# A change to a kernel

A Trainium2 kernel in Tile. Each change is traced through the code before it is run; then its result is given, and at the end why.

## The inputs

From the reference program:

~~~python
D_MODEL = 1024
BATCH = 1
SEQ = 1024
DEPTH = 1
DEC_BATCH = 8
DEC_SEQ = 1
PAST_LEN = 1024
PAGE_SIZE = 128
HEAD_DIM = 64
N_HEADS_A = D_MODEL // 128
N_KV_A = N_HEADS_A // 4
GROUP_A = N_HEADS_A // N_KV_A
CMP_BLK = 32
CMP_STRIDE = 16
SLC_BLK = 64
N_SEL = 16
WINDOW = 512
Q_BLOCK = 128
C_CONV = D_MODEL // 2
CONV_W = 31
N_MEM = 256
N_HEADS_M = 4
D_FF = ((8 * D_MODEL // 3 + 127) // 128) * 128
FFN_CONV_W = 3
ROPE_THETA = 500000.0
ROPE_DIM = HEAD_DIM // 4
EPS = 1e-6
BIG = 1e9
N_ROW_COMP = 4
Q_A_COLS = N_HEADS_A * HEAD_DIM
KV_A_COLS = 3 * 2 * N_KV_A * HEAD_DIM
GATE_A_COLS = 3 * N_HEADS_A
GLU_COLS = 2 * C_CONV
Q_M_COLS = N_HEADS_M * HEAD_DIM
MERGE_COLS = 3 * D_MODEL
IN_COLS = Q_A_COLS + KV_A_COLS + GATE_A_COLS + GLU_COLS + Q_M_COLS + MERGE_COLS
kernel_name = 'nsa_conformer_memory_hybrid_step'
~~~

The reference program's inputs, by name, type and shape:

~~~text
x_prompt: float32 [1, 1024, 1024]
x_sample: float32 [8, 1, 1024]
cache_nsa: float32 [1, 80, 128, 4, 2, 64]
cache_win: float32 [1, 8, 512, 2, 2, 64]
cache_conv: float32 [1, 8, 30, 512]
cache_ffn: float32 [1, 8, 2, 2816]
cache_mem: float32 [1, 8, 256, 2, 4, 64]
page_table: int32 [8, 8]
mem_prompt: float32 [1, 256, 1024]
norm_attn: float32 [1, 1024]
w_in: float32 [1, 1024, 5656]
q_norm: float32 [1, 64]
k_norm: float32 [1, 3, 64]
cmp_pe: float32 [1, 2, 32, 64]
w_cmp: float32 [1, 2, 32, 64, 64]
w_o_nsa: float32 [1, 512, 1024]
conv_w: float32 [1, 31, 512]
conv_b: float32 [1, 512]
conv_ln_g: float32 [1, 512]
conv_ln_b: float32 [1, 512]
w_o_conv: float32 [1, 512, 1024]
norm_mem: float32 [1, 1024]
w_mem_kv: float32 [1, 1024, 512]
mq_norm: float32 [1, 64]
mk_norm: float32 [1, 64]
w_o_mem: float32 [1, 256, 1024]
w_out: float32 [1, 1024, 1024]
norm_ffn: float32 [1, 1024]
w_ffn_up: float32 [1, 1024, 5632]
ffn_conv_w: float32 [1, 3, 2816]
ffn_conv_b: float32 [1, 2816]
w_ffn_down: float32 [1, 2816, 1024]
~~~

## The kernel

This version passes the check below. Parts that the changes do not touch are left out, as marked.

~~~python
import math
from contextlib import ExitStack
import concourse.bass as bass
import concourse.tile as tile
from concourse import mybir
F = mybir.dt.float32
R = mybir.dt.float32r
I32 = mybir.dt.int32
AF = mybir.ActivationFunctionType
OP = mybir.AluOpType
AX = mybir.AxisListType
PSUM = bass.MemoryType.PSUM
DRAM = bass.MemoryType.DRAM
T = 1032
TS = 1024
NB = 8
TW = 344
TH = 516
TP_ = 258
EPS = 1e-6
BIGM = 1e30
TINY = 1.17549435e-38
ROPE_SHUF = [(i + 8) % 16 if i < 16 else i for i in range(32)]
VEC = {}
# ... lines 25 to 29 left out
NVEC = _off
W_Q, W_KV, W_A, W_B, W_QM, W_GM = 0, 4, 10, 14, 18, 20
# ... lines 32 to 35 left out
class Plan:
    LAT = {("PE", "ACT"): 200, ("PE", "DVE"): 290, ("ACT", "DVE"): 150, ("ACT", "PE"): 280, ("DVE", "PE"): 260,
           ("DVE", "ACT"): 180, ("POOL", "PE"): 240, ("ACT", "ACT"): 150, ("DVE", "DVE"): 125, ("POOL", "POOL"): 100,
           ("PE", "PE"): 0}
    def __init__(self):
        self.on, self.opt, self.prio, self.count = False, False, None, 0
        self.acc, self.new, self.wait, self.free, self.done = {}, [], {}, {}, []
    @staticmethod
    def is_ap(x):
        return hasattr(x, "tensor") and hasattr(x, "ap")
    def box(self, x):
        t, ap, off = x.tensor, x.ap, x.offset
        if bass.MemoryType.DRAM in str(x.space):
            return t.name, (0, 1, off, off + 1 + sum((n - 1) * abs(s) for s, n in ap)), None
        if t.name not in self.at:
            return t.name, (0, 128, 0, 512), None
        s0 = ap[0][0]
        start, end = self.at[t.name]
        p, f = off // s0, start + off % s0
        return "sbuf", (p, p + ap[0][1], f, f + 1 + sum((n - 1) * abs(s) for s, n in ap[1:])), (start, end, t.name)
    def touch(self, o, name, box, tile, write):
        t = tile if tile else (box[2], box[3], name)
        for part in range(t[0] // 512, (t[1] - 1) // 512 + 1):
            l = self.acc.setdefault((name, part), [])
            for b, q, w, u in l:
                if (write or w) and q is not o:
                    if u[2] == t[2]:
                        hit = b[0] < box[1] and box[0] < b[1] and b[2] < box[3] and box[2] < b[3]
                    else:
                        hit = u[0] < t[1] and t[0] < u[1]
                    if hit:
                        o.deps[q] = o.deps.get(q, False) or (w and not write)
            if write:
                l[:] = [e for e in l if not (box[0] <= e[0][0] and e[0][1] <= box[1] and
                                             (box[2] <= e[3][0] and e[3][1] <= box[3] if e[3][2] != t[2] else
                                              box[2] <= e[0][2] and e[0][3] <= box[3]))]
            l.append((box, o, write, t))
    def record(self, eng, method, f, a, k):
# ... lines 74 to 90 left out
        if eng == "PE":
            self.touch(o, "group " + a[0].tensor.name, (0, 1, 0, 1), None, k.get("start", True))
        if method == "activation" and a[2] not in (AF.Copy, AF.Square):
            self.touch(o, "table", (0, 1, 0, 1), None, False)
        o.ns, o.lat = self.cost(eng, method, a, k, outs, ins)
# ... lines 96 to 98 left out
    def record_any(self, forms):
        o, outs, ins = self.record(*forms[0])
        o.alts = {}
        for eng, method, f, a, k in forms:
            o.alts[eng] = ((lambda f=f, a=a, k=k: f(*a, **k)),) + self.cost(eng, method, a, k, outs, ins)
    def table(self, eng, fn):
        o = Op()
        o.eng, o.fn, o.n, o.opt, o.prio, o.deps, o.ns, o.lat, o.alts = eng, fn, self.count, False, self.count, {}, 1300.0, 0, None
        self.count += 1
        self.touch(o, "table", (0, 1, 0, 1), None, True)
        self.new.append(o)
    @staticmethod
    def cost(eng, method, a, k, outs, ins):
        def size(x):
            return math.prod(x.shape[1:])
        n = max([size(x) for x in outs + ins if Plan.is_ap(x) and bass.MemoryType.DRAM not in str(x.space)] or [0])
        psum = any(bass.MemoryType.PSUM in str(x.space) for x in ins)
        aps = sum(1 for x in ins if size(x) == 1 and n > 1)
        if "dma" in method:
            x = outs[0]
# ... lines 119 to 125 left out
        if eng == "POOL":
            return (2.1 * n + 150.0 if method == "tensor_tensor" else 0.8333 * n + 161.0 + 83.0 * aps), 0
        two = method in ("tensor_copy", "tensor_scalar", "memset") and not psum
        return (0.52 if two else 1.0417) * n + 69.0 + 61.0 * aps, 0
    def flush(self):
# ... lines 131 to 163 left out
    def enter(self, o):
        o.ready = {e: max([self.after(q, e, raw) for q, raw in o.deps.items()] or [0.0]) for e in (o.alts or (o.eng,))}
        for e in o.ready:
            self.wait.setdefault(e, []).append(o)
    def first(self, e, o):
        end = max(self.free.get(e, 0.0), o.ready[e]) + o.alts[e][1]
        for x in o.alts:
            if x != e:
                t = max(self.free.get(x, 0.0), o.ready[x])
                t += sum(q.alts[x][1] if q.alts else q.ns for q in self.wait[x]
                         if q is not o and (q.prio, q.n) < (o.prio, o.n) and q.ready[x] <= t)
                if t + o.alts[x][1] < end:
                    return False
        return True
    def after(self, q, e, raw):
        if q.eng == e and not raw:
            return q.end
        return q.end + q.lat + self.LAT.get((q.eng, e), 200)
class Engine:
    def __init__(self, plan, name, eng):
        self._p, self._n, self._e = plan, name, eng
    def __getattr__(self, method):
        f = getattr(self._e, method)
        if not self._p.on:
            return f
        return lambda *a, **k: self._p.record(self._n, method, f, a, k)
class Arena:
    def __init__(self, nc, words, table):
        self.nc, self.table, self.live, self.count, self.at, self.twin = nc, table, {}, 0, {}, {}
        self.base = -(-nc.sbuf_base // 32) * 32
        nc.alloc_sbuf_tensor("slab", [128, words], F)
    def tensor(self, name, shape, dtype, word):
        self.count += 1
        x = self.nc.alloc_sbuf_tensor_at(f"{name}_{self.count}", list(shape), dtype, offset=self.base + 4 * word).ap()
        self.at[x.tensor.name] = (word, word + math.prod(shape[1:]))
        return x
    def plain(self, x):
        if x.tensor.name not in self.twin:
            self.twin[x.tensor.name] = self.tensor("plain", x.shape, F, self.at[x.tensor.name][0])
        return self.twin[x.tensor.name]
class Scope:
    def __init__(self, arena, name):
        self.arena, self.name, self.tiles, self.turn = arena, name, {}, {}
        self.at, self.end = arena.table[name]
        self.start = self.at
        for n, x in arena.live.items():
            assert self.end <= x.start or x.end <= self.start, (name, n)
        arena.live[name] = self
    def tile(self, shape, dtype, name, bufs=1):
        l = self.tiles.setdefault(name, [])
        i = self.turn.get(name, -1) + 1
        self.turn[name] = i
        if i < bufs:
            n = math.prod(shape[1:])
            s = self.at
            self.at += -(-n // 8) * 8
            assert self.at <= self.end, (self.name, self.at - self.start)
            x = self.arena.tensor(name, shape, dtype, s)
            l.append(x)
        return l[i % min(bufs, len(l))]
    def close(self):
        del self.arena.live[self.name]
class Banks:
    def __init__(self, pool):
        self.all = [pool.tile([128, 512], F, name=f"bank{i}") for i in range(8)]
        self.turn = {}
    def use(self, **names):
        self.names = {k: [self.all[i] for i in v] for k, v in names.items()}
    def __call__(self, name):
        i = self.turn.get(name, -1) + 1
        self.turn[name] = i
        return self.names[name][i % len(self.names[name])]
def drain(g):
    for _ in g:
        pass
def body(tc, d):
    nc = tc.nc
    top = ExitStack()
    with top:
        pass
        _body(tc, nc, d, top)
GM0, GM1 = 0, 19
E0, LL = ('a', 'vp'), 'pp'
GQ = 'a'
VH, VL = 'p', 'v'
KB, PB, SB, HB, JB, LA = 2, 2, 3, 3, 2, 2
TP, VP = 2, 1
BK, BQ = 'av', 'aav'
PF = (0, 4, 1)
PW, OB = 2, 2
SK = 1
MB = 3
W4, PG, PFB, QL, KL, PHB = ("p", "p"), "a", 2, "v", "v", 4
WORDS = 53200
_REL = {"bp": (25344, 2072), "vm": (24320, 1024), "gp": (13080, 6768), "gp2": (0, 7928), "ap": (19848, 4472), "mp": (0, 8320),
        "x0": (0, 12680), "kcp": (20296, 2304), "kc": (0, 19488), "dq": (22600, 2744), "kd": (9712, 10584), "ke": (0, 21312),
        "q4": (0, 27400), "e1": (0, 20640), "ep": (20640, 3784), "gp5": (20640, 3784)}
LAY = {"cp": (0, 1496), "rp": (1496, 6616), "rw": (6616, 8152), "fs": (6616, 8152), "xb": (28792, 37048), "xt": (8152, 24664),
# ... lines 262 to 267 left out
FP, GSB, OTB, CVP = 0.0, 3, 4, 8e5
AH, BP = 2.5, 4.0
SLK = {'PE': 30.0, 'ACT': 60.0, 'DVE': 60.0, 'POOL': 60.0, 'SP': 60.0}
GP = (2, 5, 8, 11, 14, 17, 20)
HE, LE, UPL, DNL = "ap", "vp", 3, 8
ORD = (7, 6, 5, 4, 3, 2, 1, 0)
RB, RW, TB, VB, KH = 3, 3, 2, 2, 'p'
def _body(tc, nc, d, top):
    dp = top.enter_context(tc.tile_pool(name="dp", bufs=1, space=DRAM))
# ... lines 277 to 279 left out
    bank = Banks(top.enter_context(tc.tile_pool(name="psum", bufs=1, space=PSUM)))
# ... lines 281 to 284 left out
    ET = mybir.EngineType
    MANUAL = {ET.PE, ET.Activation, ET.DVE, ET.Pool}
    plan.on = True
    def table(name):
        plan.table("ACT", lambda: tc.keep_in_program_order(nc.scalar.preload_act_table_set(name)))
    def hi(e, out, in_, scale=None):
        if e == "a":
            act.activation(out, in_, AF.Copy, scale=1.0 if scale is None else scale)
        elif e == "p":
            pool.tensor_scalar(out, in_, 1.0 if scale is None else scale, 0.0, op0=OP.mult, op1=OP.add)
        elif scale is None:
            vec.tensor_copy(out, in_)
        else:
            vec.tensor_scalar(out, in_, scale, None, op0=OP.mult)
    def lo(e, out, in_, h):
        (vec if e == "v" else pool).tensor_tensor(out, in_, h.bitcast(F), op=OP.subtract)
    def either(*forms):
        plan.record_any([(e._n, m, getattr(e._e, m), a, k) for e, m, a, k in forms])
    def hi_(out, in_, engines="ap"):
        f = {"a": (act, "activation", (out, in_, AF.Copy), dict(scale=1.0)),
             "p": (pool, "tensor_scalar", (out, in_, 1.0, 0.0), dict(op0=OP.mult, op1=OP.add)),
             "v": (vec, "tensor_copy", (out, in_), {})}
        either(*[f[e] for e in engines])
    def two_(out, x, y, op, engines="vp"):
        either(*[({"v": vec, "p": pool}[e], "tensor_tensor", (out, x, y), dict(op=op)) for e in engines])
    def lo_(out, in_, h, engines="vp"):
        two_(out, in_, h.bitcast(F), OP.subtract, engines)
    def split_(h, l, x):
        hi_(h, x, HE)
        lo_(l, x, h, LE)
    def halves2(z, x, f):
        act.activation(z, f, AF.Copy, scale=V("hs"))
        vec.scalar_tensor_tensor(x, f, V("hm"), z.bitcast(F), OP.mult, OP.add)
    ident = cp.tile([128, 128], F, name="ident")
    vt = cp.tile([128, NVEC], F, name="vt")
    ones_f = cp.tile([128, 128], F, name="ones_f")
    bd_f = cp.tile([128, 128], F, name="bd_f")
    ones = cp.tile([128, 128], R, name="ones")
    bd = cp.tile([128, 128], R, name="bd")
# ... lines 324 to 329 left out
    def V(n, i=0):
        return vt[:, VEC[n] + i:VEC[n] + i + 1]
    specs = []
    def add_chunk(ap, n):
        ids = []
        for k0 in range(0, n, 4):
            m = min(4, n - k0)
            ids.append((len(specs), k0, m))
            specs.append((ap[:, k0:k0 + m], m))
        return ids
    LEAD = 3
    ws = {"dma": 0, "split": 0, "engines": E0, "lead": LEAD}
    wt_tiles, w_tiles = {}, {}
    def w_dma(i):
        ap, n = specs[i]
        t = rw.tile([128, 4, 128], F, name="wt", bufs=3)
        keep = plan.prio
        if plan.opt:
            plan.prio = ws.get("prio", 5e5)
        sp.dma_start(t[:, :n], ap)
        plan.prio = keep
        wt_tiles[i] = t
    def w_split(i):
# ... lines 353 to 357 left out
        h = rp.tile([128, 4, 128], R, name="wh", bufs=5)
        l = rp.tile([128, 4, 128], R, name="wl", bufs=5)
# ... lines 360 to 364 left out
    def w_get(i):
        while ws["split"] < min(i + ws["lead"], len(specs)):
            while ws["dma"] < min(ws["split"] + 3, len(specs)):
                w_dma(ws["dma"])
                ws["dma"] += 1
            w_split(ws["split"])
            ws["split"] += 1
        while ws["dma"] < min(ws["split"] + 3, len(specs)):
            w_dma(ws["dma"])
            ws["dma"] += 1
        assert ws["split"] - i <= 5
        return w_tiles[i]
    def mm3(ps, wh, wl, xh, xl, start, stop, **k):
        pe.matmul(ps, wh, xh, start=start, stop=False, **k)
        pe.matmul(ps, wh, xl, start=False, stop=False, **k)
        pe.matmul(ps, wl, xh, start=False, stop=stop, **k)
# ... lines 381 to 397 left out
    def rstd(ss, c, y0, ty, n):
        p = ss.shape[0]
        act.activation(y0, ss, AF.Ln, scale=c, bias=EPS)
        act.activation(y0, y0, AF.Exp, scale=-0.5)
        vec.scalar_tensor_tensor(ty, ss, EPS / c, y0, OP.add, OP.mult)
        vec.scalar_tensor_tensor(ty, ty, -0.5 * c, y0, OP.mult, OP.mult)
        vec.scalar_tensor_tensor(ty, ty, 1.5, y0, OP.add, OP.mult)
    hpool, ap_, xp_ = Scope(arena, "hpool"), Scope(arena, "ap"), Scope(arena, "x0")
    H = [(hpool.tile([128, 8, TW], R, name=f"hh{t}"), hpool.tile([128, 8, TW], R, name=f"hl{t}")) for t in range(3)]
    smp = hpool.tile([128, 10, NB], F, name="smp")
    qD = dp.tile([4, 128, T], F, name="qD")
    kvD = dp.tile([6, 128, T], F, name="kvD")
    qmD = dp.tile([2, 128, T], F, name="qmD")
    kmD = dp.tile([2, 128, 256], F, name="kmD")
    cnD = dp.tile([4, 128, T], F, name="cnD")
    omD = dp.tile([2, 128, T], F, name="omD")
    gaD = dp.tile([24, T], F, name="gaD")
    gmD = dp.tile([24, 128, T], F, name="gmD")
    xD = dp.tile([2, 8, 128, TH], F, name="xD")
    gD = dp.tile([22, 128, T], F, name="gD")
# ... lines 418 to 421 left out
    def src(n):
        s = n.rstrip("0123456789")
        m = int(n[len(s):])
        if s == "mem":
            return d.wmem[m]
        return d.w_in[{"a": W_A, "b": W_B, "qm": W_QM, "q": W_Q, "kv": W_KV, "gm": W_GM}[s] + m]
# ... lines 428 to 431 left out
    mh = xp_.tile([128, 8, 256], R, name="mh")
    ml = xp_.tile([128, 8, 256], R, name="ml")
    nrm = xp_.tile([128, 12, 3], F, name="nrm")
# ... lines 435 to 437 left out
    def load_n(t):
        x = xp_.tile([128, 3, 1024], F, name="xn", bufs=2)
        for i, (o, n) in enumerate(tiles[:3 if t < 3 else 2]):
            sp.dma_start(x[:n, i], d.xN[t * TW + o:t * TW + o + n] if t < 3 else d.memN[o:o + n])
        xns[t] = x
# ... lines 443 to 450 left out
    def head_norm1(z, n, dim=128):
        sq = ap_.tile([128, TW], F, name="sq", bufs=3)
        sh = ap_.tile([128, TW], R, name="sqh", bufs=3)
        sl = ap_.tile([128, TW], R, name="sql", bufs=3)
        act.activation(sq[:dim, :n], z, AF.Square)
        hi("p", sh[:dim, :n], sq[:dim, :n])
        lo("p", sl[:dim, :n], sq[:dim, :n], sh[:dim, :n])
        return sh, sl
    def head_norm2(z, n, shl, gain, out, dim=128):
        ss = bank("nn")
        pe.matmul(ss[:dim, :n], bd[:dim, :dim], shl[0][:dim, :n], start=True, stop=False)
        pe.matmul(ss[:dim, :n], bd[:dim, :dim], shl[1][:dim, :n], start=False, stop=True)
        y0 = ap_.tile([128, TW], F, name="y0", bufs=2)
        ty = ap_.tile([128, TW], F, name="ty", bufs=2)
        rstd(ss[:dim, :n], 1.0 / 64, y0[:dim, :n], ty[:dim, :n], n)
        vec.scalar_tensor_tensor(out, z, gain, ty[:dim, :n], OP.mult, OP.mult)
    def norm_in(t, gain, hh, hl):
# ... lines 468 to 470 left out
        for i, (o, n) in enumerate(ts):
            junk = xp_.tile([128, 1024], F, name="junk")
# ... lines 473 to 491 left out
    omT = bp.tile([128, 2, T], F, name="omT")
    vm = Scope(arena, "vm")
    VM = vm.tile([128, 2, 4, 128], R, name="VM")
    def memory():
        for m in range(4):
            ps = bank("pj")
            drain(unit(chunks["mem%d" % m], ps[:, :256], lambda k: (mh[:, k], ml[:, k]), range(8)))
            z = xp_.tile([128, TW], F, name="zm", bufs=4)
# ... lines 500 to 515 left out
    G = gp.tile([128, 4, 30 + T], F, name="G")
    CV = [gp.tile([128, T], F, name="CV")] + [G[:, c, 30:30 + T] for c in range(3)]
    cst = gp.tile([128, 4, NB, 31], F, name="cst")
    cstp = [gp.tile([128, NB, 31], F, name=f"cstp{i}") for i in range(2)]
# ... lines 520 to 534 left out
    def tok(t):
        return slice(t * TW, (t + 1) * TW)
    cfs = {}
    def cf(n):
        if n not in cfs:
            cfs[n] = gp2.tile([128, T], F, name="cf", bufs=2)
        return cfs[n]
    qg = cp.tile([128, 2], F, name="qg")
# ... lines 543 to 545 left out
    def post(n, t, ps):
# ... lines 547 to 551 left out
        if s == "b":
            sg = gp2.tile([128, TW], F, name="zS", bufs=4)
# ... lines 554 to 560 left out
        if s in ("q", "qm") or n in ("kv2", "kv4"):
            z = gp2.tile([128, TW], F, name="zS", bufs=4)
# ... lines 563 to 565 left out
            def second():
# ... lines 567 to 569 left out
                else:
                    head_norm2(z, TW, shl, gain, z)
                    sw = gp2.tile([128, TW], F, name="sw", bufs=2)
# ... lines 573 to 591 left out
            def second():
                if m in (3, 5):
                    vec.tensor_copy(smp[:, 6 if m == 3 else 7], o[:, TS:T])
                    sp.dma_start(kvD[1 if m == 3 else 3], o)
                    sp.dma_start(d.o_rows[3] if m == 3 else d.o_win[1], o)
                else:
                    sp.dma_start(d.o_rows[m], o)
                    sp.dma_start(kvD[4 + m], o)
            return second
        if s == "gm":
            o = hpool.tile([128, TW], F, name="gst", bufs=GSB)
# ... lines 603 to 609 left out
    def flush():
        while later:
            later.pop(0)()
    def project(names, touter=False):
        seq = [(n, t) for t in range(3) for n in names] if touter else [(n, t) for n in names for t in range(3)]
        for n, t in seq:
            ps = bank("pj")
            for c in unit(chunks[n], ps[:, :TW], lambda k: (H[t][0][:, k], H[t][1][:, k]), range(8)):
# ... lines 618 to 631 left out
    ropeC = gp2.tile([128, T], F, name="ropeC")
    ropeS = gp2.tile([128, T], F, name="ropeS")
# ... lines 634 to 637 left out
    gaw = gp2.tile([128, 8, 24], F, name="gaw")
    sp.dma_start(gaw, d.wga)
    gah = gp2.tile([128, 8, 64], R, name="gah")
# ... lines 641 to 643 left out
    gat = gp2.tile([32, T], F, name="gat")
    for t in range(3):
# ... lines 646 to 649 left out
        z = gp2.tile([128, TW], F, name="zS", bufs=4)
# ... lines 651 to 659 left out
    oS = cp.tile([128, NB, 8], F, name="oS")
    mp = Scope(arena, "mp")
    def mem_attention():
        K1 = mp.tile([128, 4, 256], R, name="k1m")
        K2 = mp.tile([128, 4, 256], R, name="k2m")
        KD = arena.plain(K2)
# ... lines 666 to 671 left out
        def load_q(h):
            q = mp.tile([128, T], R, name="qsm", bufs=2)
            for r in range(2):
                sp.dma_start(arena.plain(q)[r * 64:(r + 1) * 64], qmD[h // 2, (h % 2) * 64:(h % 2 + 1) * 64])
            Qs[h] = q
        def stack(h):
            s_ = Qs[h]
            for c in range(3):
                halves2(mp.tile([128, TW], R, name="qz", bufs=1), s_[:, tok(c)], arena.plain(s_)[:, tok(c)])
# ... lines 681 to 685 left out
        def scores(h, ip):
            S = bank("S")
            stt = mp.tile([128, 8], F, name="mst", bufs=3)
            Pm = mp.tile([128, 2, 256], F, name="mP", bufs=MB)
# ... lines 690 to 701 left out
        def values(h, ip):
# ... lines 703 to 707 left out
            ph = mp.tile([128, 512], R, name="mph", bufs=2)
            pl = mp.tile([128, 512], R, name="mpl", bufs=2)
# ... lines 710 to 716 left out
            z = mp.tile([64, 256], F, name="mz", bufs=1)
            act.activation(z, pv[64:128, :256], AF.Copy)
            vec.tensor_tensor(omT[(h % 2) * 64:(h % 2 + 1) * 64, h // 2, ip * 256:(ip + 1) * 256], pv[0:64, :256], z, op=OP.add)
            yield 450.0
        seq = [(h, ip) for h in range(4) for ip in range(4)]
        scores(*seq[0])
        yield 450.0
        for n, (h, ip) in enumerate(seq):
            if ip == 1 and h + 1 < 4:
                stack(h + 1)
            if ip == 3 and h + 2 < 4:
                load_q(h + 2)
            if n + 1 < len(seq):
                scores(*seq[n + 1])
                yield 450.0
            yield from values(h, ip)
    def conv_norm():
        sp.dma_start(d.o_convs, cst)
        for t in range(3):
            ss = bank("nn")
            for c in range(4):
                z = CV[c][:, tok(t)]
                sh = ap_.tile([128, TW], R, name="sqh", bufs=3)
                sl = ap_.tile([128, TW], R, name="sql", bufs=3)
# ... lines 741 to 752 left out
            y0 = ap_.tile([128, TW], F, name="y0", bufs=2)
            ty = ap_.tile([128, TW], F, name="ty", bufs=2)
# ... lines 755 to 766 left out
    KCF = VCF = None
    kcb = cp.tile([64, 4], F, name="kcb")
    idx = hpool.tile([128, NB], I32, name="idx")
    def page_index():
        p1 = bp.tile([128, NB], I32, name="pt1")
        sp.dma_start(p1, d.pt)
        vec.tensor_scalar(idx, p1, 16.0, V("pm"), op0=OP.mult, op1=OP.add)
    def gather(out, src_, b):
        pool.indirect_dma_start(out=out.rearrange("p r c -> p (r c)"), out_offset=None, in_=src_, in_offset=bass.IndirectOffsetOnAxis(ap=idx[:, b:b + 1], axis=0))
    def compress():
        kp = Scope(arena, "kc")
        wch, wcl, rtp = [], [], []
        for c in range(2):
            w = kp.tile([128, 8, 128], F, name="wcf", bufs=1)
            sp.dma_start(w, d.wcmp[c])
            h = kp.tile([128, 8, 128], R, name=f"wch{c}")
            l = kp.tile([128, 8, 128], R, name=f"wcl{c}")
# ... lines 784 to 787 left out
            rf = kp.tile([128, TS], F, name="rf", bufs=1)
            sp.dma_start(rf, kvD[4 + c, :, 0:TS])
            rtp.append((kp.tile([128, 8, 256], R, name=f"rth{c}"), kp.tile([128, 8, 256], R, name=f"rtl{c}")))
            for par in range(2):
                for g in range(2):
# ... lines 793 to 795 left out
                    z = kp.tile([128, 64, 8], F, name="rfz", bufs=1)
                    act.activation(z[par * 64:(par + 1) * 64], i_, AF.Copy)
                    lo("v", ll, z[par * 64:(par + 1) * 64], hh)
            pq = kp.tile([128, 8, 2], F, name="pq", bufs=2)
# ... lines 800 to 803 left out
        def load(b):
            r = kp.tile([128, 8, 256], F, name="raw", bufs=2)
            gather(r, d.cnc, b)
            raw[b] = r
# ... lines 808 to 810 left out
        def ymm(c, rh, rl, n):
            Y = bank("sm")
            for l in range(8):
                mm3(Y[:, :n], wch[c][:, l], wcl[c][:, l], rh[:, l, :n], rl[:, l, :n], l == 0, l == 7)
            return Y
        def comb(Y, ng, dst, c):
            z = kp.tile([64, 4, 64], F, name="cz", bufs=2)
            act.activation(z[:, :ng], Y[64:128, :ng * 64].rearrange("p (s n) -> p s n", n=64), AF.Copy)
            vec.scalar_tensor_tensor(dst[:, :, 0:63], Y[0:64, :ng * 64].rearrange("p (s n) -> p s n", n=64)[:, :, 0:63],
                                     kcb[:, c:c + 1], z[:, :ng, 1:64], OP.add, OP.add)
        for c in range(2):
            vec.memset((KCF, VCF)[c], 0.0)
            Y = ymm(c, rtp[c][0], rtp[c][1], 130)
# ... lines 824 to 827 left out
        for pair in range(4):
            RT = [(kp.tile([128, 8, 256], R, name=f"rth{c}"), kp.tile([128, 8, 256], R, name=f"rtl{c}")) for c in range(2)]
# ... lines 830 to 846 left out
            for c in range(2):
                Y = ymm(c, RT[c][0], RT[c][1], 256)
# ... lines 849 to 851 left out
    K12c = cp.tile([128, 2, 2, 64], R, name="K12c")
    VCP = cp.tile([64, 2, 128], R, name="VCP")
    dqs = _D0()
    def decode_prep():
        dq = sc["dq"] = Scope(arena, "dq")
        Qb = (dq.tile([128, 512], R, name="qbh"), dq.tile([128, 512], R, name="qbl"))
        Qa = (dq.tile([128, 64], R, name="qah"), dq.tile([128, 64], R, name="qal"))
        Qm = (dq.tile([128, 2, 256], R, name="qmh"), dq.tile([128, 2, 256], R, name="qml"))
        kn = (dq.tile([128, 2, 8], R, name="knh"), dq.tile([128, 2, 8], R, name="knl"))
        vn = dq.tile([8, 2, 2, 128], R, name="vn")
        mk = dq.tile([64, 16], F, name="mk")
        g64 = dq.tile([64, 3], F, name="g64")
        dqs.Qb, dqs.Qa, dqs.Qm, dqs.kn, dqs.vn, dqs.mk, dqs.g64 = Qb, Qa, Qm, kn, vn, mk, g64
        kp = Scope(arena, "kd")
        KC = (kp.tile([128, NB, 64], R, name="kch"), kp.tile([128, NB, 64], R, name="kcl"))
        VC = (kp.tile([64, NB, 128], R, name="vch"), kp.tile([64, NB, 128], R, name="vcl"))
        sh = kp.tile([128, 10, 8], R, name="smh")
        sl = kp.tile([128, 10, 8], R, name="sml")
# ... lines 870 to 894 left out
        nat = kp.tile([8, 3, 128], F, name="nat")
# ... lines 896 to 905 left out
        rc = kp.tile([64, 2, 64], F, name="rc")
        sp.dma_start(rc, d.rc)
        kf = KCF.rearrange("p s n -> p (s n)")
        for i in range(4):
            z = kf[:, i * 288:(i + 1) * 288]
            sq = kp.tile([64, 288], F, name="ksq", bufs=2)
            s0 = kp.tile([64, 288], R, name="ks0", bufs=2)
            s1 = kp.tile([64, 288], R, name="ks1", bufs=2)
# ... lines 914 to 919 left out
            y0 = kp.tile([64, 288], F, name="ky0", bufs=2)
            ty = kp.tile([64, 288], F, name="kty", bufs=2)
# ... lines 922 to 924 left out
        sw = kp.tile([64, 18, 64], F, name="ksw")
# ... lines 926 to 929 left out
        kh = kp.tile([64, 18, 64], R, name="kch_")
        kl = kp.tile([64, 18, 64], R, name="kcl_")
# ... lines 932 to 955 left out
        S = bank("S")
# ... lines 957 to 959 left out
        cm = kp.tile([64, 64], F, name="cm")
        sp.dma_start(cm, d.cm64)
        ix = kp.tile([64, 14], F, name="ix")
        sp.dma_start(ix, d.ix14)
        bd4 = kp.tile([64, 64], F, name="bd4")
        sp.dma_start(bd4, d.bd4)
        Pc = kp.tile([64, 64], F, name="Pc")
        st = kp.tile([64, 8], F, name="cst_")
# ... lines 968 to 971 left out
        pc = kp.tile([64, 64], F, name="pc")
# ... lines 973 to 981 left out
        imp = kp.tile([64, 14], F, name="imp")
        e = kp.tile([64, 14], F, name="ime")
# ... lines 984 to 990 left out
        pt2 = kp.tile([64, NB, 16], R, name="cpt")
# ... lines 992 to 998 left out
        z = kp.tile([128, NB, 8], F, name="oz")
# ... lines 1000 to 1005 left out
    def decode():
        Qb, Qa, Qm, kn, vn, mk, g64 = dqs.Qb, dqs.Qa, dqs.Qm, dqs.kn, dqs.vn, dqs.mk, dqs.g64
        kp = Scope(arena, "ke")
        mn = kp.tile([64, 8], F, name="mn")
        sp.dma_start(mn, d.mn)
        sel = kp.tile([16, 12], F, name="sel")
        sp.dma_start(sel, d.sel)
        zero = kp.tile([64, 1], F, name="zero3")
        vec.memset(zero, 0.0)
        raw = {}
        def load(kv, b):
            rs = kp.tile([128, 8, 128], F, name="rs", bufs=RB)
            gather(rs, (d.cnk, d.cnv)[kv], b)
            rw = kp.tile([128, 512], F, name="rw", bufs=RW)
            rm = kp.tile([128, 2, 256], F, name="rm", bufs=RW)
            if kv == 0:
                sp.dma_start(rw, d.cwk[b])
                sp.dma_start(rm, d.cmk[b])
            else:
                sp.dma_start(rw.rearrange("p (t c) -> p t c", c=128), d.cw[b, :, 128:256].rearrange("(t p) c -> p t c", p=128))
                sp.dma_start(rm, d.cmv[b].rearrange("(t p) c -> p t c", p=128))
            raw[kv, b] = (rs, rw, rm)
        todo = [(kv, b) for kv in range(2) for b in range(NB)]
        def load_next():
            if todo:
                load(*todo.pop(0))
# ... lines 1032 to 1034 left out
        st = kp.tile([64, 16], F, name="dst")
        Sb = kp.tile([64, 1552], F, name="Sb")
# ... lines 1037 to 1041 left out
        S = [bank("S"), bank("S"),
             bank("nn")]
        Sm = bank("sm")
        for b in range(NB):
            rs, rw, rm = raw.pop((0, b))
            for n, src_ in enumerate((rs[:, 0:4], rs[:, 4:8], rw, rm.rearrange("p c n -> p (c n)"))):
                kh = kp.tile([128, 512], R, name="kth", bufs=TB)
                kl = kp.tile([128, 512], R, name="ktl", bufs=TB)
# ... lines 1050 to 1059 left out
                else:
                    for c in range(2):
                        q2 = [Qm[x][:, c, b * 32:(b + 1) * 32] for x in range(2)]
                        mm3(Sm[0:32, 0:256], q2[0], q2[1], kh[:, c * 256:(c + 1) * 256], kl[:, c * 256:(c + 1) * 256],
                            b == 0 and c == 0, b == NB - 1 and c == 1)
                yield 650.0
            load_next()
        Pm = kp.tile([32, 256], F, name="dPm")
        mke = kp.tile([64, 128], F, name="mke")
# ... lines 1069 to 1089 left out
        P = kp.tile([128, 12, NB, 16], R, name="dP")
        Pn = kp.tile([8, 2, NB, 16], R, name="dPn")
        P2 = kp.tile([128, 2, NB, 8], R, name="dP2")
        def halves(o, i_, n):
            hi("a", o[..., 0:n], i_)
            lo("v", o[..., n:2 * n], i_, o[..., 0:n])
# ... lines 1096 to 1113 left out
        for b in range(NB):
            rs, rw, rm = raw.pop((1, b))
            vS = kp.tile([128, 12, 2, 128], R, name="vS", bufs=VB)
            vM = kp.tile([128, 2, 2, 256], R, name="vM", bufs=VB)
# ... lines 1118 to 1130 left out
            zs = kp.tile([16, 2, 128], F, name="zs", bufs=2)
            zm = kp.tile([8, 2, 2, 128], F, name="zm", bufs=1)
# ... lines 1133 to 1149 left out
    def side():
# ... lines 1151 to 1162 left out
        KCF = kcp.tile([64, 18, 64], F, name="KCF")
        VCF = kcp.tile([64, 18, 64], F, name="VCF")
# ... lines 1165 to 1169 left out
    def gates(m):
        drain(project(["gm%d" % m]))
    drain(side())
    bp.close()
    oD = dp.tile([4, 128, T], F, name="oD")
    q4 = Scope(arena, "q4")
    zero = q4.tile([128, 1], F, name="zero")
    vec.memset(zero, 0.0)
    mw = q4.tile([128, 640], F, name="mw")
    mc = q4.tile([128, 8, 64], F, name="mc")
    sp.dma_start(mw, d.mw)
    sp.dma_start(mc, d.mc)
    GT = q4.tile([128, 8, 24], F, name="GT")
    VN, KK, QS = {}, {}, {}
    bank.use(**B4)
    def load4():
        return q4.tile([128, 2, 1024], F, name="Ps", bufs=PB)
    def build_k(g, bi):
        kk = q4.tile([128, 2, TS], R, name="KK", bufs=2)
        f = arena.plain(kk)[:, 1]
        for r in range(2):
            sp.dma_start(f[r * 64:(r + 1) * 64], kvD[2 * bi, g * 64:(g + 1) * 64, 0:TS])
        for c in range(2):
            w = slice(c * 512, (c + 1) * 512)
            hi("a", kk[:, 0, w], f[:, w])
            lo("v", kk[:, 1, w], f[:, w], kk[:, 0, w])
        KK[g, bi] = kk
    def build_q(g, hp):
        qs = q4.tile([128, 2, TS], R, name="QS", bufs=2)
        for j in range(2):
            h = 4 * g + 2 * hp + j
            f = arena.plain(qs)[:, j]
            for r in range(2):
                sp.dma_start(f[r * 64:(r + 1) * 64], qD[h // 2, (h % 2) * 64:(h % 2 + 1) * 64, 0:TS])
            for c in range(4):
                halves2(q4.tile([128, 256], R, name="qz"), qs[:, j, c * 256:(c + 1) * 256], f[:, c * 256:(c + 1) * 256])
        QS[g, hp] = qs
    def build_g():
        gaf = load4()[:, 0]
        sp.dma_start(gaf[0:24], gaD[:, 0:TS])
        tr = bank("PT")
        for i in range(8):
            pe.transpose(tr[:, i * 24:(i + 1) * 24], gaf[0:24, i * 128:(i + 1) * 128], ident[0:24, 0:24])
        act.activation(GT, tr[:, 0:192].rearrange("p (i c) -> p i c", c=24), AF.Copy)
    def build_v(bi):
        f = load4()[:, 0]
        sp.dma_start(f, kvD[1 + 2 * bi, :, 0:TS])
        for g in range(2):
            VN[g, bi] = q4.tile([128, 8, 128], R, name=f"VN{g}{bi}")
# ... lines 1219 to 1227 left out
    def unit4(g, i, hp, br):
# ... lines 1229 to 1232 left out
        P = q4.tile([128, 2, 1024 if br == "s" else 704], F, name="P" + br, bufs=2)
        st = q4.tile([128, 24], F, name="st", bufs=6)
# ... lines 1235 to 1237 left out
        for hh in range(2):
            q = qs[:, hh, i * 128:(i + 1) * 128]
            pieces = [(0, n)] if n <= 512 else [(0, n - 512), (n - 512, 512)]
            for x, (c, m) in enumerate(pieces):
                S = bank("S")
# ... lines 1243 to 1253 left out
        if br == "w":
            S = bank("S")
# ... lines 1256 to 1264 left out
        vec.reciprocal(st[:, 8:8 + ns], st[:, 4:4 + ns])
        if br == "w" and i == 0:
            vec.tensor_scalar(st[:, 10:12], st[:, 10:12], V("vd"), None, op0=OP.mult)
        c = (8 if br == "s" else 16) + h
# ... lines 1269 to 1281 left out
        for x, grp in enumerate(groups):
            tr = bank("PT")
            ph = q4.tile([128, 512], R, name="ph", bufs=PHB)
            pl = q4.tile([128, 512], R, name="pl", bufs=PHB)
# ... lines 1286 to 1291 left out
            ng[0] += 1
            if PG[ng[0] % len(PG)] == "p" and w == 128:
                pf = P[:, :, grp[0] * 128:(grp[-1] + 1) * 128].rearrange("p h (y k) -> p y h k", k=128)
                u_, h_, l_ = [z[:, :m].rearrange("p (y h k) -> p y h k", h=2, k=128) for z in (tr, ph, pl)]
# ... lines 1296 to 1301 left out
            for y, kt in enumerate(grp):
                v = VCP[:, g] if kt == "c" else VN[g, bi][:, k0 // 128 + kt]
                first = br == "w" and x == 0 and y == 0
                pe.matmul(pv, v, ph[:w, y * 256:(y + 1) * 256], start=first, stop=False)
            for y, kt in enumerate(grp):
                v = VCP[:, g] if kt == "c" else VN[g, bi][:, k0 // 128 + kt]
                last = br == "s" and x == len(groups) - 1 and y == len(grp) - 1
                pe.matmul(pv, v, pl[:w, y * 256:(y + 1) * 256], start=False, stop=last)
        if br == "s":
            oT = q4.tile([128, 128], F, name="oT", bufs=OTB)
            z = q4.tile([64, 256], F, name="ez")
# ... lines 1313 to 1325 left out
    oz = q4.tile([128, 4, NB], F, name="oz4")
# ... lines 1327 to 1336 left out
    for n, (g, i, hp, br) in enumerate(keys4):
        if (i, br) == (ORD[3], "w"):
            plan.prio = p0 + n + BP
            if hp == 0:
                build_q(g, 1)
            elif g == 0:
                build_q(1, 0)
        if (g, i, hp, br) == (1, ORD[0], 0, "w"):
# ... lines 1345 to 1353 left out
    oC = [e1.tile([128, 4, T], R, name=f"oC{x}") for x in range(2)]
    oM = [e1.tile([128, 2, T], R, name=f"oM{x}") for x in range(2)]
    oN = [e1.tile([128, 4, T], R, name=f"oN{x}") for x in range(2)]
    for x, (X, src_) in enumerate([((oC[0][:, c], oC[1][:, c]), cnD[c]) for c in range(4)] +
                                   [((oM[0][:, c], oM[1][:, c]), omD[c]) for c in range(2)] + [((oN[0][:, c], oN[1][:, c]), oD[c]) for c in range(4)]):
        f = ep.tile([128, T], F, name="ld5", bufs=3)
        sp.dma_start(f, src_)
        if x < 4:
            for t in range(3):
                sg = ep.tile([128, TW], F, name="sg5", bufs=2)
# ... lines 1364 to 1373 left out
    def pj():
        return bank("pj")
    Y = [yp.tile([128, 8, T], R, name=f"y{x}") for x in range(2)]
    branches = ((1, oC, 0, range(0, 4)), (2, oM, 4, range(4, 6)), (0, oN, 6, range(6, 10)))
    gq = {}
    def gate_load(m, br):
        g = gp5.tile([128, T], F, name="g5", bufs=2)
        sp.dma_start(g, gmD[br * 8 + m])
        gq[m, br] = g
    seq5 = [(m, b) for m in range(8) for b in branches]
    gate_load(0, 1)
    for n, (m, (br, X, k0, ks)) in enumerate(seq5):
# ... lines 1386 to 1389 left out
        for t in range(3):
            ps = pj()
            drain(unit(wo_ids[m], ps[:, :TW], lambda k: (X[0][:, k - k0, tok(t)], X[1][:, k - k0, tok(t)]), ks))
            if br == 1:
                yf = gp5.tile([128, TW], F, name=f"yf{t}", bufs=1)
                gq["y", t] = yf
                vec.tensor_tensor(yf, ps[:, :TW], g[:, tok(t)], op=OP.mult)
            else:
                yf = gq["y", t]
                z = gp5.tile([128, TW], F, name="yz", bufs=2)
# ... lines 1400 to 1407 left out
    X2 = [xs.tile([128, 8, TH], F, name=f"x2{h}") for h in range(2)]
# ... lines 1409 to 1413 left out
    XB = {n: [xb.tile([128, 4, TH], R, name=f"B{n}{x}") for x in "hl"] for n in "12"}
    defer = []
    def split(X, z, n):
        split_(X[0][n], X[1][n], z)
    def ffn_rstd(ss):
        y0 = wp.tile([128, TH], F, name="y0_")
        ty = wp.tile([128, TH], F, name="ty_")
        for x in range(2):
            rstd(ss[x][:, :TP_], 1.0 / 1024, y0[:, pieces[x]], ty[:, pieces[x]], TP_)
        return ty
    def ffn_z(h, k, ty):
        z = X2[h][:, k]
        vec.scalar_tensor_tensor(z, z, V("nf", k), ty, OP.mult, OP.mult)
        return z
    def run_defer():
        old = list(defer)
        del defer[:]
        for f in old:
            f()
    norm0 = []
    for h in range(2):
        ss = [bank("ss") for x in range(2)]
        for m in range(8):
            for x in range(2):
# ... lines 1438 to 1443 left out
                sq = wp.tile([128, TP_], F, name="sq_", bufs=3)
                sh = wp.tile([128, TP_], R, name="sqh_", bufs=3)
                sl = wp.tile([128, TP_], R, name="sql_", bufs=3)
# ... lines 1447 to 1449 left out
                def sums(m=m, ss=ss[x], sh=sh, sl=sl):
                    pe.matmul(ss[:, :TP_], ones, sh, start=(m == 0), stop=False)
                    pe.matmul(ss[:, :TP_], ones, sl, start=False, stop=(m == 7))
# ... lines 1453 to 1464 left out
                def one(k=k):
                    split(XB["12"[k // 4]], ffn_z(0, k, ty0), (slice(None), k % 4))
                norm0.append(one)
    yp.close()
    rw.close()
    xt = Scope(arena, "xt")
    for n in "6753":
        XB[n] = [xt.tile([128, 4, TH], R, name=f"B{n}{x}") for x in "hl"]
    t2_ = arena.tensor("t2", [128, 4, TH], F, arena.at[XB["3"][1].tensor.name][0])
    uS = [us.tile([128, 2 + T], F, name=f"uS{i}") for i in range(2)]
    ty1 = ffn_rstd(ss)
    wst = {"raw": 0, "prep": 0, "slot": 0}
    raws, slot = {}, {}
    s1t = [wx.tile([128, 512], F, name="s1"), us.tile([128, 512], F, name="s1")]
    rawt = [wx.tile([128, 1024], F, name=f"raw{i}") for i in range(4)]
    NU = 22
    units = [("u", p) if v == 0 else ("v", p) for p in range(11) for v in range(2)]
    dgroups = [(0, 4), (4, 4), (8, 4), (12, 4), (16, 4), (20, 2)]
    units += [("d", j, p) for j in range(len(dgroups)) for p in range(4)]
    PR = "1267453"
    seq = [(n, p) for n in range(2) for p in "12"] + [(0, "6"), (1, "6")] + [(n, p) for n in range(2) for p in PR[3:]]
    seq += [(n, p) for n in range(2, len(units)) for p in PR]
    def raw_load(n):
        u = units[n]
        if u[0] == "d":
            c0, nc_ = dgroups[u[1]]
            t = rawt[n % 2][:, :nc_ * 256].rearrange("p (c m) -> p c m", m=256)
            sp.dma_start(t, d.wdn[u[2]][:, c0:c0 + nc_])
            k = nc_ // 2
            raws[n] = {(i, j): t[:, j * k:(j + 1) * k, i * 128:(i + 1) * 128] for i in range(2) for j in range(2)}
            return
        raws[n] = {}
        for i in range(2):
            t = rawt[(2 * n + i) % 4].rearrange("p (c m) -> p c m", m=128)
            sp.dma_start(t, d.wup[(22 if u[0] == "v" else 0) + 2 * u[1] + i])
            for j in range(2):
                raws[n][i, j] = t[:, 4 * j:4 * j + 4]
    def add(out, x, y, op):
        two_(out, x, y, op)
    def w_prep(j):
        n, p = seq[j]
        if n not in raws:
            raw_load(n)
        r = raws[n]
        k = r[0, 0].shape[1]
        s1 = (s1t[n % 2] if n < NU else s1t[0][:, n % 2 * 256:])[:, :k * 128].rearrange("p (c m) -> p c m", m=128)
        if p == "6":
            add(s1, r[1, 0], r[1, 1], OP.add)
            add(r[1, 0], r[0, 0], r[1, 0], OP.subtract)
            add(r[0, 0], s1, r[0, 0], OP.subtract)
        elif p == "7":
            if n + 1 < len(units) and n + 1 not in raws:
                raw_load(n + 1)
        elif p == "3":
            add(r[0, 1], r[0, 1], r[0, 0], OP.subtract)
        src_ = {"1": r[0, 0], "2": r[0, 1], "6": r[0, 0], "5": s1, "3": r[0, 1], "7": r[1, 0], "4": r[1, 1]}[p]
        if units[n][0] == "d":
            i = wst["slot"]
            wst["slot"] += 1
            i, q = i // 2, i % 2 * 2
        else:
            i, q = wst["slot"] // 2, 0
            wst["slot"] += 2
        if i not in slot:
            slot[i] = [rp.tile([128, 4, 128], R, name=nm, bufs=5) for nm in ("wh", "wl")]
        h, l = [x[:, q:q + k] for x in slot[i]]
        split_(h, l, src_)
        w_tiles["s", j] = (h, l)
    def product(j, B, lead):
        n, p = seq[j]
        while wst["prep"] < min(j + lead + 1, len(seq)):
            w_prep(wst["prep"])
            wst["prep"] += 1
# ... lines 1538 to 1542 left out
        for x in range(2):
            o = ps[x][:, :TP_]
            for y in range(k):
                mm3(o, wh[:, y], wl[:, y], B[p][0][:, y, pieces[x]], B[p][1][:, y, pieces[x]],
                    y == 0 and p in "152", y == k - 1 and p in "432", skip_group_check=p != "2")
            yield x, o
    bk = {}
    bank.use(A=(0, 1, 2, 3), B=(4, 5), C=(6, 7))
    fs = Scope(arena, "fs")
    FS = fs.tile([128, 22, NB, 3], F, name="FS")
    UO = fs.tile([128, 22, 2], F, name="UO")
    sp.dma_start(FS, d.cffn)
    v11 = v1.tile([128, TH], F, name="v11")
    vS = {(0, 0): v11, (0, 1): fs.tile([128, TH], F, name="v12")}
    gA = {}
    def take_u(c, i):
        u = uS[i]
        a = fa.tile([128, T], F, name="ua", bufs=4)
# ... lines 1561 to 1566 left out
        s3 = fs.tile([128, NB, 3], F, name="s3", bufs=2)
# ... lines 1568 to 1573 left out
    def up_product(j):
        n, p = seq[j]
        kind, pr = units[n]
        for x, ps in product(j, XB, UPL):
            def out(i, h):
                if kind == "u":
                    return uS[i][:, 2 + h * TH + x * TP_:2 + h * TH + (x + 1) * TP_]
                return vS[i, h][:, pieces[x]]
            if p in "167":
                act.activation(out(*{"1": (0, 0), "6": (0, 1), "7": (1, 1)}[p]), ps, AF.Copy)
            elif p in "235":
                o = out(*{"2": (0, 0), "3": (0, 1), "5": (1, 1)}[p])
                vec.tensor_tensor(o, o, ps, op=OP.add)
            elif kind == "u":
                act.activation(out(1, 0), ps, AF.Copy)
            else:
                a = gA[2 * pr + 1][:, pieces[x]]
                vec.tensor_tensor(a, a, ps, op=OP.mult)
        if kind == "u" and p in "35":
            take_u(2 * pr + (p == "5"), int(p == "5"))
        if kind == "v":
# ... lines 1595 to 1604 left out
    A_ = (slice(None),)
    def sub(o, x, y):
        two_(o, x, y, OP.subtract)
    def norm1(p):
        for k in range(4):
            t2, a, b = t2_[:, k], Z1[:, k], Z1[:, k + 4]
            if p == 0:
                two_(a, a, ty1, OP.mult)
                two_(t2, a, Z0[:, k], OP.add)
                split(XB["6"], t2, A_ + (k,))
            elif p == 1:
                split(XB["7"], a, A_ + (k,))
                two_(b, b, ty1, OP.mult)
            elif p == 2:
                sub(Z0[:, k + 4], Z0[:, k + 4], t2)
                split(XB["4"], Z0[:, k + 4], A_ + (k,))
            elif p == 3:
                sub(Z0[:, k], b, t2)
                split(XB["5"], Z0[:, k], A_ + (k,))
# ... lines 1624 to 1628 left out
    XB["4"] = [x4.tile([128, 4, TH], R, name=f"B4{x}") for x in "hl"]
    late = {(1, "1"): 1, (0, "6"): 2, (1, "6"): 3, (0, "7"): 4}
    table("gelu_apprx_tanh_and_others")
    def g_load(g, part):
        c0, n = dgroups[g]
        k = n // 2
        sp.dma_start((rB if part else rA)[:, :k], gD[c0 + part * k:c0 + (part + 1) * k].rearrange("c p t -> p c t"))
    nup = 7 * NU
    for j in range(nup):
        if j == nup - 14:
            ga = Scope(arena, "ga")
            rA = ga.tile([128, 2, T], F, name="rA")
            g_load(0, 0)
        up_product(j)
        if seq[j] in late:
            norm1(late[seq[j]])
        if seq[j] == (0, "7"):
            xs.close()
            fa = Scope(arena, "fa")
            vS[1, 1] = fa.tile([128, TH], F, name="v22")
# ... lines 1649 to 1653 left out
    S_ = {n: Scope(arena, n) for n in ("g0a", "g0b", "g1a", "g1b", "fs", "acc", "acc0", "ra", "rb")}
    rB = S_["g0b"].tile([128, 2, T], F, name="rB")
    tmp = S_["fs"].tile([128, 2, TH], F, name="tmp")
    acc = [S_["acc0"].tile([128, T], F, name=f"acc{m}") for m in range(2)] + [S_["acc"].tile([128, T], F, name=f"acc{m}") for m in range(2, 8)]
    xr = [S_[n].tile([128, TH], F, name="xr") for n in ("ra", "rb")]
    GB = [{}, {}]
    for p, sc_ in zip("1267453", ("g0b", "g0b", "g0b", "g0a", "g0a", "g0a", "g0a")):
        GB[0][p] = [S_[sc_].tile([128, 2, TH], R, name=f"G{p}{x}") for x in "hl"]
    for p, sc_ in zip("1267453", ("g1a",) * 6 + ("g1b",)):
        GB[1][p] = [S_[sc_].tile([128, 2, TH], R, name=f"G{p}{x}") for x in "hl"]
    def g_prep(g):
# ... lines 1665 to 1668 left out
        X = GB[g % 2]
        def sp_(p, f):
            split_(X[p][0][n_], X[p][1][n_], f)
# ... lines 1672 to 1693 left out
    for g in range(len(dgroups)):
        if g + 1 < len(dgroups):
            g_load(g + 1, 0)
            g_load(g + 1, 1)
        ahead = g_prep(g + 1) if g + 1 < len(dgroups) else iter(())
        for p in range(4):
            for q in range(7):
                if p * 7 + q in GP:
                    next(ahead, None)
                P = seq[j][1]
                for x, ps in product(j, {q: [v[:, :dgroups[g][1] // 2] for v in w] for q, w in GB[g % 2].items()}, DNL):
                    def o(i, h):
                        return acc[2 * p + i][:, h * TH + x * TP_:h * TH + (x + 1) * TP_]
                    t_ = {"1": ((0, 0),), "2": ((0, 0),), "6": ((0, 1),), "7": ((1, 1),), "4": ((1, 0),), "5": ((1, 1),), "3": ((0, 1),)}[P]
                    for i, h in t_:
                        if g == 0 and P in "1674":
                            act.activation(o(i, h), ps, AF.Copy)
                        else:
                            vec.tensor_tensor(o(i, h), o(i, h), ps, op=OP.add)
                j += 1
            if p == 3:
                drain(ahead)
            if 0 < g < 5:
                m, h = 2 * p + (g - 1) // 2, (g - 1) % 2
                x_ = xr[p % 2]
                sp.dma_start(x_, xD[h, m])
                two_(acc[m][:, h * TH:(h + 1) * TH], acc[m][:, h * TH:(h + 1) * TH], x_, OP.add)
            if g == len(dgroups) - 1:
                for m in range(2 * p, 2 * p + 2):
                    for h in range(2):
                        y = slice(h * TH, (h + 1) * TH)
# ... lines 1725 to 1728 left out
_OUTS = {
# ... lines 1730 to 1733 left out
def _constants():
# ... lines 1735 to 1738 left out
    def rope(pos):
        ang = pos.astype(f)[None, :] * inv[:, None]
        C = np.ones((64, len(pos)), f)
        S = np.zeros((64, len(pos)), f)
        C[0:8] = C[8:16] = np.cos(ang)
        S[0:8] = -np.sin(ang)
        S[8:16] = np.sin(ang)
        return C, S
    C, S = rope(np.concatenate([np.arange(1024), np.full(8, 1024)]))
    c["ropeC"], c["ropeS"] = np.concatenate([C, C]), np.concatenate([S, S])
    end = np.arange(64) * 16 + 31
    C, S = rope(end)
# ... lines 1751 to 1762 left out
    c["ix14"] = np.tile(np.arange(1, 15, dtype=f), (64, 1))
# ... lines 1764 to 1766 left out
    m[:, 0:8] = np.tile(np.eye(8, dtype=f), (2, 1))
    m[0:8, 8:12] = np.tile(np.eye(4, dtype=f), (2, 1))
    c["sel"] = m
    return c
def _pack(x):
    import numpy as np
    A = np.ascontiguousarray
    x = {k: np.asarray(v) for k, v in x.items()}
    o = dict(_constants())
    def chunked(w, cols):
        k = w.shape[0] // 128
        return A(w.reshape(k, 128, cols // 128, 128).transpose(2, 1, 0, 3))
# ... lines 1779 to 1811 left out
    def put(n, a):
        v[:, VEC[n]:VEC[n] + a.shape[1]] = a
# ... lines 1814 to 1832 left out
def _unpack(r):
    import numpy as np
    A = np.ascontiguousarray
# ... lines 1836 to 1847 left out
def _build(arrays, stop=9):
    import concourse.bacc as bacc
    nc = bacc.Bacc("TRN2", target_bir_lowering=False, num_devices=1)
    d = _D()
    d.stop = stop
    for n, a in arrays.items():
        setattr(d, n, nc.dram_tensor("in_" + n, a.shape, mybir.dt.from_np(a.dtype), kind="ExternalInput").ap())
    for n, shape in _OUTS.items():
        setattr(d, n, nc.dram_tensor(n, shape, F, kind="ExternalOutput").ap())
    with tile.TileContext(nc) as tc:
        body(tc, d)
    return nc
def kernel(**inputs):
    from concourse.bass_utils import run_bass_kernel_spmd
    arrays = _pack(inputs)
    nc = _build(arrays)
    r = run_bass_kernel_spmd(nc, [{"in_" + n: a for n, a in arrays.items()}], core_ids=[0])
    return _unpack(r.results[0])
~~~

## The check

Each version is built for the chip and then run in the instruction-level simulator with its race detector on. The run must end, and the outputs must be finite and agree with the reference within bounds. A version can fail by a data race, a semaphore race, a deadlock, NaN or inf, wrong values, a read of memory that it has not written, or a refusal by the build. The simulator fills memory that was never written with NaN and refuses most reads of bytes that still belong to an earlier tile. Tile gives a tile its slot at its first write; tiles of one tag take their slots in the order in which the code first writes them, while other ready work may be reordered; a deadlock over slots is found when the kernel is built.

## Change 1, to the kernel above

~~~diff
--- before.py
+++ after.py
@@ -1481,9 +1481,9 @@
     units = [("u", p) if v == 0 else ("v", p) for p in range(11) for v in range(2)]
     dgroups = [(0, 4), (4, 4), (8, 4), (12, 4), (16, 4), (20, 2)]
     units += [("d", j, p) for j in range(len(dgroups)) for p in range(4)]
-    PR = "1267453"
+    PR, PD = "1267453", "1265734"
     seq = [(n, p) for n in range(2) for p in "12"] + [(0, "6"), (1, "6")] + [(n, p) for n in range(2) for p in PR[3:]]
-    seq += [(n, p) for n in range(2, len(units)) for p in PR]
+    seq += [(n, p) for n in range(2, len(units)) for p in (PR if n < NU else PD)]
     def raw_load(n):
         u = units[n]
         if u[0] == "d":
@@ -1512,7 +1512,7 @@
             add(s1, r[1, 0], r[1, 1], OP.add)
             add(r[1, 0], r[0, 0], r[1, 0], OP.subtract)
             add(r[0, 0], s1, r[0, 0], OP.subtract)
-        elif p == "7":
+        elif p == ("7" if n < NU else "5"):
             if n + 1 < len(units) and n + 1 not in raws:
                 raw_load(n + 1)
         elif p == "3":
~~~

### Trace

1. Hunk by hunk.
   - Hunk 1 adds `PD = "1265734"` and builds `seq` with it for units n >= NU = 22, the "d" units. It touches weight preparation order (`rawt`, `s1t`, `wh`/`wl`), the PSUM chains in `product`, and the updates of `acc` in the down loop.
   - Hunk 2 moves the prefetch `raw_load(n + 1)` for "d" units from p "7" to p "5". It touches `rawt`.

2. Positions in `seq`. The first part holds 4 + 2 + 8 = 14 entries for units 0 and 1. Units 2..21 keep seven each, so `nup = 7 * NU` = 154 is still the first "d" entry. Each "d" unit still has seven entries, so `p * 7 + q` and `j += 1` keep step. The keys in `late` concern n = 0 and 1 only. The counts close.

3. Does the new order break the weight operands? For a "d" unit, "1" reads `r[0, 0]` and "2" reads `r[0, 1]`. Then "6" makes s1 = r10 + r11, r10 = r00 - r10, r00 = s1 - r00. After that "5" takes s1, "7" takes r10, "3" makes r01 - r00 and takes it, "4" takes r11. No later step needs a value that an earlier one destroyed. The `elif p == "3"` arm stays reachable, because "3" matches neither value of the changed test. The weights are right.

4. Does the prefetch at "5" overwrite live raw weights? At n = 22, "5" loads unit 23 into `rawt[1]`, while unit 22 lies in `rawt[0]`. `rawt[1]` last served unit 20, (2*20 + 1) % 4 = 1, whose seven preparations are recorded already. For n = 30, the target is `rawt[1]`, last used by unit 29, also fully prepared. At n = 45 `n + 1 < len(units)` is 46 < 46, so nothing loads. `s1t[0]` still alternates halves by `n % 2 * 256`. Closed: the load overwrites only a finished unit's buffer.

5. Weight slots: "d" products take half a slot each, and DNL = 8 keeps products j..j+8 prepared. From an even or an odd slot index that spans five slots, matching `bufs=5`. The order of letters does not matter here.

6. PSUM chains: `start` is raised for "1", "5", "2". The chain 1, 6, 7, 4 and the chain 5, 3 each keep their internal order, but 5 now begins before 7. If both lay in one bank, the start of "5" would clear bits under the first chain; the Trainium skill's page "PSUM — Partial Sum Buffer" says such a clear makes the next matmul overwrite. The bank choice is in left-out lines of `product`; `bank.use(A=(0, 1, 2, 3), B=(4, 5), C=(6, 7))` offers three separate families. This point stays open and carries no verdict.

7. Do the accumulator updates depend on order? The map sends "7" to (1, 1) and "5" to (1, 1) as well; "6" and "3" share (0, 1); "1" and "2" share (0, 0). At g == 0, `P in "1674"` does `act.activation(o(i, h), ps, AF.Copy)`, an overwrite that initialises; the other letters do `vec.tensor_tensor(o(i, h), o(i, h), ps, op=OP.add)`.
   - Old order: 7 copies into (1, 1), then 5 adds.
   - New order at g = 0, p = 0: 5 adds onto `acc[1][:, 516:774]` and `acc[1][:, 774:1032]`, which nothing has written as `acc`; then 7 copies over the same columns.
   
   The contribution of "5" is lost. The same happens for p = 1, 2, 3, hitting `acc[3]`, `acc[5]`, `acc[7]`.

8. Other targets at g = 0: "6" copies (0, 1) before "3" adds; "1" copies before "2"; "4" copies (1, 0) alone. For g = 1..5 every letter adds, so order is harmless there. The loss occurs once per p, and no later line restores it.

9. What does the early add read? `acc` comes from `arena.tensor` at fixed words of the slab, memory that earlier scopes share. The layout lines for "acc" and "acc0" are left out. `arena.plain` and `t2_` already reach the same bytes under other names, so a stale read there is not shown to be refused. Whatever the sum is, even NaN, the "7" copy replaces every column of it: both pieces cover 516..1031. A refusal of unwritten bytes remains possible but unproved.

10. Ordering of those accesses: `touch` records write after write on the same tensor, so the DVE add is traced before the ACT copy, and Tile adds the wait between them; no race arises.

11. Weighing: the certain fault on every schedule is the lost "5" product of group 0, covering four of 22 feed-forward chunks, in odd output blocks and columns 516..1031. Finite wrong outputs are forecast; an unwritten read at the early add is the lesser alternative.

Verdict before the run: it gives wrong values (chance of passing: 3 in 100).

### Result

The version read memory that it had not written, or went out of bounds.

~~~text
RuntimeError: Attempt to read data for sbuf tensor acc1_302_380 (id: 308) accessed memory that's potentially conflicting with
  - g5_244_322 (line 197, 
~~~

## Trying a fix

Step 7 found the early add of "5", and step 9 its possible refusal. The message, cut after "line 197,", names `acc1_302_380`, the target `acc[1]`; `g5_244_322` is the first conflicting earlier tile it lists. The initialising copy must belong to "5", now first at (1, 1), keeping `PD`.

~~~diff
--- before.py
+++ after.py
@@ -1707,5 +1707,5 @@
                     t_ = {"1": ((0, 0),), "2": ((0, 0),), "6": ((0, 1),), "7": ((1, 1),), "4": ((1, 0),), "5": ((1, 1),), "3": ((0, 1),)}[P]
                     for i, h in t_:
-                        if g == 0 and P in "1674":
+                        if g == 0 and P in "1654":
                             act.activation(o(i, h), ps, AF.Copy)
                         else:
~~~

At g = 0 the copies become "1", "6", "5" and "4", the first letter in `PD` for each of the four targets; "2", "7" and "3" then add, so nothing unwritten is read and no product is lost. The up phase keeps `PR` and its own tests. No space or count changes. The remaining risk is the left-out bank choice in `product`: chain 5, 3 now opens inside chain 1, 6, 7, 4, which is harmless if their banks differ, as the three families suggest. Chance of passing: 88 in 100.

The patched version passed the check.

The run confirms that copying "5" first cures the fault with `PD` and the prefetch at "5" kept; it adds no order beyond that, and the one line serves all four values of p. The chains' separate banks, which the forecast took from the family names, rest on left-out lines of `product` and are not proven for the chip, on which the patched version was not run.

## Why change 1 failed

The deciding rule is in the check's description: the simulator refuses most reads of bytes that still belong to an earlier tile. Before the change, the order "1267453" let "7" copy into `(1, 1)` before "5" added, so the guard's letters matched the first writer of each target.

A chip would be harmed too, by the code alone (not run): "7" would copy over the sum, so the "5" product of group 0 would be lost in `acc[1]`, `acc[3]`, `acc[5]` and `acc[7]`.

The trace in hindsight. Step 7 reached the cause. Step 9 went wrong about the refusal, which the check's description states for such bytes. It held that "a stale read there is not shown to be refused" because `arena.plain` and `t2_` reach the same bytes under other names. That alias is no evidence: in the printed lines the bytes reached through `arena.plain` and `t2_` are written under that same name before they are read, whereas `acc[1]` is read before any write under its name. The add runs before the overwriting copy, so the run stops at the read and never reaches the wrong values. Step 11 therefore put the consequence that comes later first.

The PSUM question of step 6 is no fault shown by a run: the patched version keeps "5" before "7" and passed in the simulator, but it was not run on a chip. The deciding steps that hold are 7 and 10.

To carry over. When a change reorders products that share an accumulator, check that the branch that copies is still the first to touch each target. If an add now comes first, and the bytes still belong to an earlier tile, expect the checker to refuse that read before any wrong value can appear.
